# A change to a kernel

A Trainium2 kernel in raw Bass. Each change is traced through the code before it is run; then its result is given, and at the end why.

## The inputs

From the reference program:

~~~python
D_MODEL = 1024
BATCH = 1
SEQ = 256
DEPTH = 1
A_HEADS = 4
A_HEAD_DIM = 128
A_WIDTH = A_HEADS * A_HEAD_DIM
A_CHUNK = 128
B_WIDTH = 512
B_KERNEL = 31
C_HEADS = 8
C_NOPE = 64
C_ROPE = 32
C_QK_DIM = C_NOPE + C_ROPE
C_VDIM = 64
C_Q_RANK = 384
C_KV_RANK = 256
Q_BLOCK = 128
ROPE_THETA = 10000.0
N_BRANCHES = 3
N_EXPERTS = 16
EXPERT_FF = 1536
CAPACITY_FACTOR = 2
EPS = 1e-6
IN_SIZES = (
    A_WIDTH,
    A_WIDTH,
    A_WIDTH,
    A_WIDTH,
    4 * A_HEADS,
    2 * B_WIDTH,
    C_Q_RANK,
    C_KV_RANK,
    C_ROPE,
    N_BRANCHES * D_MODEL,
)
IN_WIDTH = int(sum(IN_SIZES))
IN_OFFSETS = tuple(int(o) for o in np.cumsum(IN_SIZES)[:-1])
GDN_HEADS = 4
GDN_DK = 128
GDN_DV = 128
HG_HEADS = 4
HG_DK = 128
HG_DV = 128
GDN_QK = GDN_HEADS * GDN_DK
GDN_V = GDN_HEADS * GDN_DV
HG_K = HG_HEADS * HG_DK
HG_V = HG_HEADS * HG_DV
D_MIX = GDN_V + HG_V
D_IN = 2 * GDN_QK + 2 * GDN_V + 2 * GDN_HEADS + 2 * HG_K + 2 * HG_V
CONV_K = 4
CHUNK = 64
N_EXPERTS_2 = 64
TOP_K = 8
def setup_inputs(seed=0):
    out = dict(first_inputs(seed))
    for name, value in second_inputs(seed + 1).items():
        if name != "x":
            out[name + "_2"] = value
    return out
def setup_inputs(seed=0):
    import zlib
    import numpy as np
    out = dict(_drawn_inputs(seed))
    spreads = {}
    factors = {'conv_ln_b': 8.355,
     'cq_norm_g': 6.627,
     'ckv_norm_g': 3.955,
     'q_norm_g': 7.836,
     'k_norm_g': 4.671,
     'norm1_w_2': 3.488,
     'gdn_norm_w_2': 23.901,
     'hg_lb_2': 4.297,
     'hg_norm_w_2': 21.193,
     'final_norm_w_2': 8.706,
     'a_norm_g': 7.57,
     'conv_b': 5.151,
     'conv_ln_g': 8.0,
     'ffn_norm_g': 5.501,
     'norm2_w_2': 7.29,
     'router_bias_2': 5.324}
    for name, (base, spread) in spreads.items():
        noise = np.random.default_rng([zlib.crc32(name.encode()), seed]).standard_normal(out[name].shape)
        drawn = base * np.exp(spread * noise) if base else spread * noise
        out[name] = __import__('jax').numpy.asarray(drawn.astype(out[name].dtype))
    for name, factor in factors.items():
        out[name] = (out[name] * factor).astype(out[name].dtype)
    return out
~~~

## The kernel

This version passes the check below. Parts that the changes do not touch are left out, as marked.

~~~python
from contextlib import ExitStack
import numpy as np
import concourse.bass as bass
from concourse import mybir
from concourse.alu_op_type import AluOpType as ALU
F32 = mybir.dt.float32
F32R = mybir.dt.float32r
ACT = mybir.ActivationFunctionType
AX = mybir.AxisListType
P = 128
S = 256
TT = S // P
D = 1024
KD = D // P
# ... lines 15 to 23 left out
def slot_of(n):
    if n < N_MIX1:
        return n % MIX1_SLOTS
    if n in ASIDE:
        return SLOTS + ASIDE.index(n)
# ... lines 29 to 40 left out
AH, AD = 4, 128
# ... lines 42 to 44 left out
E1, FF, CAP = 16, 1536, 32
GH, HH = 4, 4
CONV2 = 4
E2, DE, NG2, TOPG, TOPK = 64, 256, 8, 4, 8
ROUTE_SCALE = 2.5
LEVELS = 7
# ... lines 51 to 63 stand in the diff
    out = wide[:2]
    for i in range(14):
        out += [mixed[i], wide[i + 2]]
    return out + mixed[14:]
GROUPS = slot_groups()
N_GROUPS = len(GROUPS)
# ... lines 70 to 74 left out
VEC = dict(mix_g=8, conv_w=124, conv_b=4, ln_g=4, ln_b=4, a_g=4, cq_g=3, ckv_g=2, qn_g=96, kn_g=96,
           b_i=1, b_f=1, ffn_g=8, router=128, c=8, b_ada=48, n1w=8, conv2_w=48, a_log=1, dt=1, og=8,
           lb0=4, lb1=4, n2w=8, router2=512, rbias=64)
CST = dict(ident=128, ones=128, eps=1, row=1, tri=128, mmask=768, levels=LEVELS * 128, iota=32, gbefore=64,
# ... lines 79 to 88 left out
def build(nc, x_in, stream_in, experts_in, vec_in, cst_in, finw_in, out, order, e1_groups=E1 // 4):
    ctx = ExitStack()
    with ctx:
# ... lines 92 to 94 left out
        def sem(name):
            if name not in sems:
                sems[name] = ctx.enter_context(nc.semaphore(name))
            return sems[name]
# ... lines 99 to 105 left out
        xnT = sb("xnT", KD * S).ap().rearrange("p (k s) -> p k s", k=KD)
# ... lines 107 to 112 left out
        bank = [ctx.enter_context(nc.psum_tensor(f"bank{i}", [P, 512], F32)).ap() for i in range(8)]
# ... lines 114 to 116 left out
        def C(name, a=0, b=None):
            lo, hi = COFF[name]
            return cst[:, lo + a:(hi if b is None else lo + b)]
        ident, ones, tri = C("ident"), C("ones"), C("tri")
        def cols(base, at, *dims):
            n = int(np.prod(dims))
            v = base[:, at:at + n]
            if len(dims) == 2:
                v = v.rearrange("p (a b) -> p a b", a=dims[0])
            if len(dims) == 3:
                v = v.rearrange("p (a b c) -> p a b c", a=dims[0], b=dims[1])
            if len(dims) == 4:
                v = v.rearrange("p (a b c d) -> p a b c d", a=dims[0], b=dims[1], c=dims[2])
            return v
        def spread(v, n):
            return v.unsqueeze(2).to_broadcast([v.shape[0], v.shape[1], n])
        def repeated(v, n):
            return v.unsqueeze(1).to_broadcast([v.shape[0], n, v.shape[1]])
# ... lines 135 to 137 left out
        numbers = ctx.enter_context(nc.sbuf_tensor("numbers", [P, 2 * P], mybir.dt.uint32)).ap()
# ... lines 139 to 158 left out
            def mark(self, ins):
                ins.then_inc(self.s, 1)
                self.n += 1
                return self.n
            def settle(self, n=None):
                self.eng.wait_ge(self.s, self.n if n is None else n)
            def link(self, ins):
                self.mark(ins)
                self.settle()
        landed = [sem(f"landed{i}") for i in range(SLOTS)] + [sem("landed_extra")] * EXTRA
        piece_used = sem("piece_used")
# ... lines 170 to 227 left out
        ones_row = C("ones", 0, 1).to_broadcast([P, S])
# ... lines 229 to 307 left out
        hid2 = [work[:, w0 + DE * i:w0 + DE * (i + 1)] for i in range(2)]
        w0 += 2 * DE
        hid2T = [cols(work, w0 + DE * i, 2, P) for i in range(2)]
# ... lines 311 to 313 left out
        posT, gateT = work[0:E2, w0:w0 + S], work[0:E2, w0 + S:w0 + 2 * S]
# ... lines 315 to 319 left out
        mask2 = cols(work, w0, TT, E2)
# ... lines 321 to 323 left out
        keys, taken = work[:, w0:w0 + E2], work[:, w0 + E2:w0 + 2 * E2]
        w0 += 2 * E2
        NS = N_EXPERT_SLOTS
        slot_key, slot_owner, slot_left, slot_is = (work[:, w0 + NS * i:w0 + NS * (i + 1)] for i in range(4))
        w0 += 4 * NS
        place, slot_gate = cols(work, w0, TT, NS), cols(work, w0 + TT * NS, TT, NS)
# ... lines 330 to 333 left out
        owner, fetched = numbers[:, 0:NS], numbers[:, NS:2 * NS]
        H_BANK, Y_BANK, T_BANK, G_BANK = bank[0:4]
        y_acc = [[bank[4 + 2 * t + half] for half in range(2)] for t in range(TT)]
# ... lines 337 to 340 left out
        score, sel, msel, chosen = (cols(work, r0 + 128 * i, TT, E2) for i in range(4))
# ... lines 342 to 349 left out
        def _(pe):
# ... lines 351 to 355 left out
            def release(ins, name=None):
                ins.then_inc(piece_used, 1)
# ... lines 358 to 705 left out
            def gate_up(n, it, e, i):
# ... lines 707 to 717 left out
                for p in range(12):
# ... lines 719 to 725 left out
                    last.then_inc(piece_used, 1)
# ... lines 727 to 734 left out
            def down(n, it, e, j):
                pe.wait_ge(sem("hiddenT_ready"), e + 1)
                for q in range(6):
# ... lines 738 to 745 left out
                    last.then_inc(piece_used, 1)
# ... lines 747 to 792 left out
            def weighted_keys(n):
                if n:
                    pe.wait_ge(sem("level_ready"), n)
                kk, qq = (hk, hq) if n == 0 else (hK, hQ)
# ... lines 797 to 962 left out
            for g in range(4):
                ps = fill(f"gate_rows{g}")
                for i in range(4):
                    j = 32 + 4 * g + i
                    last = pe.matmul(ps[:, i * P:(i + 1) * P], modc[:, j:j + 1].to_broadcast([P, P]), ident,
# ... lines 968 to 984 left out
            for k in range(KD):
                j = k % 2
                last = pe.matmul(ps[E2 * j:E2 * (j + 1), 0:S], V("router2", k * E2, (k + 1) * E2), xnT[:, k, :],
# ... lines 988 to 991 left out
            for t in range(TT):
                last = pe.matmul(ps[:, t * E2:(t + 1) * E2], logit2_parts[:, t * P:(t + 1) * P], by_expert2,
                                 start=True, stop=True)
            complete(last, "router2")
            drain_banks()
            first2 = len(order)
            def next_piece(n):
# ... lines 999 to 1049 stand in the diff
                if g < N_GROUPS:
                    n = len(GROUPS[g][1])
                    ups[g] = [[at + part * n + i for i in range(n)] for part in range(2)]
                    at += 2 * n
                if g:
                    n = len(GROUPS[g - 1][1])
                    downs[g - 1] = [at + i for i in range(n)]
                    at += n
            def gather(b, q, out_):
                pe.wait_ge(sem("onehot2_ready"), b + 1)
                for kk in range(2):
                    k = 2 * q + kk
                    for t in range(TT):
                        for part in (x_high, x_low):
                            last = pe.matmul(out_[:, kk * S:(kk + 1) * S], part[:, t, k * P:(k + 1) * P],
                                             onehot2[b % 2][:, t, :], start=(t == 0 and part is x_high),
                                             stop=(t == TT - 1 and part is x_low))
                last.then_inc(sem("gathered"), 1)
            def turn_weighted(g):
                pe.wait_ge(sem("weighted2_ready"), g + 1)
                for t in range(TT):
                    last = pe.transpose(T_BANK[:, S + t * P:S + (t + 1) * P], weighted2[g % 2][:, t, :], ident)
                return last
            def gate_up2(g):
                width, slots = GROUPS[g]
                pe.wait_ge(sem("xg2_by_act"), 2 * (g // 2 + 1))
                pe.wait_ge(sem("xg2_by_dve"), 2 * (g // 2 + 1))
                for part in range(2):
                    w = [cols(next_piece(n), 0, 4, 2 * DE) for n in ups[g][part]]
                    for kk in range(4):
                        k = 4 * part + kk
                        for i in range(len(slots)):
                            c = P * (g % 2) + width * i
                            last = pe.matmul(H_BANK[width * i:width * (i + 1), :], xg2[g // 2 % 2][:, k, c:c + width],
                                             w[i][:, kk, :], start=(k == 0), stop=(k == KD - 1))
                            if kk == 3:
                                last.then_inc(piece_used, 1)
            def down2(g, half):
                width, slots = GROUPS[g]
                w = [cols(next_piece(n), 0, 2, D) for n in downs[g]]
                for f in range(2):
                    for i in range(len(slots)):
                        last = pe.matmul(Y_BANK[width * i:width * (i + 1), :],
                                         hid2T[g % 2][:, f, width * i:width * (i + 1)],
                                         w[i][:, f, half * 512:(half + 1) * 512], start=(f == 0), stop=(f == 1))
                        if f and half:
                            last.then_inc(piece_used, 1)
                if half == 0:
                    last.then_inc(sem("y_full"), 1)
            def scatter(g):
                pe.wait_ge(sem("oneT_ready"), g + 1)
                for half in range(2):
                    pe.wait_ge(sem("y_low_ready"), 2 * g + half + 1)
                    for t in range(TT):
                        for y in (y_high, y_low):
                            last = pe.matmul(y_acc[t][half], oneT[g % 3][:, t, :], y[:, half * 512:(half + 1) * 512],
# ... lines 1106 to 1148 stand in the diff
            def inverse_root(out_, in_, n):
                steps.link(act.activation(out_, in_, ACT.Ln, scale=1.0 / n,
                                          bias=C("eps")[0:in_.shape[0]]))
                return act.activation(out_, out_, ACT.Exp, scale=-0.5)
            def square_sums(n, updates=0):
                for t in range(TT):
# ... lines 1155 to 1159 left out
                inverse_root(rstd, sq_sum, D).then_inc(sem("rstd_ready"), 1)
# ... lines 1161 to 1177 left out
            inverse_root(rstd, sq_sum, D).then_inc(sem("rstd_ready"), 1)
# ... lines 1179 to 1181 left out
            for k in range(4, KD):
                ins = act.activation(xnT[:, k, 0:P], held("xT01")[:, (k - 4) * P:(k - 3) * P], ACT.Copy,
                                     scale=V("mix_g", k, k + 1))
            ins.then_inc(emptied("xT01"), 1)
            def mix_high(i):
                if i < len(by_parts):
                    n = order.index(by_parts[i])
                    act.wait_ge(landed[slot_of(n)], 16 * landings(n))
                    if i >= 3:
                        act.wait_ge(piece_used, order.index(by_parts[i - 3]) + 1)
# ... lines 1192 to 1195 left out
            act.activation(x1_high, xnT, ACT.Copy).then_inc(sem("factor_high"), 1)
# ... lines 1197 to 1377 left out
            for q in range(2, 4):
                act.wait_ge(piece_used, order.index(f"wo{q - 2}") + 1)
# ... lines 1380 to 1387 left out
            inverse_root(rstd, sq_sum, D).then_inc(sem("rstd_ready"), 1)
# ... lines 1389 to 1409 left out
            def gate_of(it, j):
                done = first1 + 12 if j == 0 else it * 72 + (first1 + 6 + 18 * j)
                act.wait_ge(piece_used, done)
# ... lines 1413 to 1416 left out
            def outputs_of(it, last_group):
                act.wait_ge(piece_used, it * 72 + (first1 + (72 if last_group else 84)))
# ... lines 1419 to 1443 left out
            def read(name, out_, width=512, func=ACT.Copy, **kw):
                act.wait_ge(*full(name))
                n = out_.shape[0]
                act.activation(out_, held(name)[0:n, 0:width], func, **kw).then_inc(emptied(name), 1)
# ... lines 1448 to 1471 left out
            def split2_high(i):
                n = order.index(by_parts2[i])
                act.wait_ge(landed[slot_of(n)], 16 * landings(n))
                if i >= 2:
                    act.wait_ge(piece_used, order.index(by_parts2[i - 2]) + 1)
                act.activation(part2_high[i % 2], ring[slot_of(n)].ap(), ACT.Copy).then_inc(sem("w_high"), 1)
            act.wait_ge(sem("xnT_ready"), 4)
            act.activation(x2_high, xnT, ACT.Copy).then_inc(sem("factor_high"), 1)
# ... lines 1480 to 1576 left out
            for n in range(1, LEVELS):
# ... lines 1578 to 1596 left out
                else:
                    for i in {4: [0], 5: [1], 6: [2, 3]}[n]:
                        act.wait_ge(piece_used, N_PIECES + i - SLOTS + 1)
# ... lines 1600 to 1614 left out
            first2 = order.index("sha")
# ... lines 1616 to 1625 left out
            modulated_rest("xW")
            tokens2_high(1)
            act.preload_act_table_set("sigmoid_and_others")
            act.wait_ge(*full("router2"))
            act.activation(wide(score), held("router2")[:, 0:TT * E2],
                           ACT.Sigmoid).then_inc(emptied("router2"), 1)
# ... lines 1632 to 1648 stand in the diff
                    k = 2 * q + i
                    ins = act.activation(xg2[b % 2][:, k, :], in_[:, i * S:(i + 1) * S], ACT.Identity,
                                         scale=scol1[:, k:k + 1], bias=modc[:, 16 + k:17 + k])
                ins.then_inc(sem("xg2_by_act"), 1)
            def gates_of(g):
                act.activation(gate_junk, T_BANK[:, S:2 * S], ACT.Copy,
                               accum_out=place_gate[:, g:g + 1]).then_inc(sem("place_gate_ready"), 1)
            def y_of(g, half):
                act.wait_ge(sem("y_full") if half == 0 else piece_used,
                            g + 1 if half == 0 else first2 + 3 + used_after_down(g))
                if g:
# ... lines 1660 to 1667 stand in the diff
                b, q = g // 2 + 1, 2 * (g % 2)
                if g < N_GROUPS:
                    act.wait_ge(piece_used, first2 + 3 + used_after_up(g))
# ... lines 1671 to 1685 stand in the diff
            for t in range(TT):
                act.wait_ge(sem("x_updated"), 2 * TT + t + 1)
                steps.link(act.activation(xn_t[:, t, :], x_t[:, t, :], ACT.Square,
                                          accum_out=sq_sum[:, t:t + 1]))
                inverse_root(rstd[:, t:t + 1], sq_sum[:, t:t + 1], D).then_inc(sem("rstd_ready"), 1)
        @block.vector
        def _(dve):
            steps = Steps(dve, sem("vector_steps"))
            tt, ts, stt = dve.tensor_tensor, dve.tensor_scalar, dve.scalar_tensor_tensor
# ... lines 1695 to 1701 left out
            def scale_x(n):
                dve.wait_ge(sem("rstd_ready"), n)
                for t in range(TT):
                    ts(xn_t[:, t, :], x_t[:, t, :], rstd[:, t:t + 1], None, ALU.mult).then_inc(sem("x_normed"), 1)
            scale_x(1)
            for t, half in ((0, 0), (1, 0), (1, 1)):
                dve.wait_ge(*full(f"xT{t}{half}"))
                tt(xnT[:, 4 * half:4 * half + 4, t * P:(t + 1) * P], cols(held(f"xT{t}{half}"), 0, 4, P),
# ... lines 1710 to 1712 left out
            by_32 = ident.rearrange("p (a b) -> p a b", b=32)[:, :, 0]
            dve.tensor_reduce(quarters, by_32, AX.X, ALU.add).then_inc(sem("c_ready"), 1)
            dve.wait_ge(sem("factor_high"), 1)
            tt(x1_low, xnT, x1_high, ALU.subtract).then_inc(sem("factor_low"), 1)
            def mix_rest(i):
                n = order.index(by_parts[i])
                dve.wait_ge(sem("w_high"), i + 1)
                tt(ring_r[slot_of(n)].ap(), ring[slot_of(n)].ap(), part_high[i % 3],
                   ALU.subtract).then_inc(sem("w_rest"), 1)
# ... lines 1722 to 1727 left out
            stt(rows[4], rows[1], -1.0, rows[1], ALU.mult, ALU.max).then_inc(sem("forget_abs"), 1)
# ... lines 1729 to 1911 left out
            def factor_low(name, low, whole, high):
                dve.wait_ge(sem("factor_high"), split_factor(name))
                tt(low, whole, high, ALU.subtract).then_inc(sem("factor_low"), 1)
# ... lines 1915 to 1917 left out
            def weights_rest(name, high):
                n = order.index(name)
                dve.wait_ge(sem("w_high"), split_weights(name))
                tt(ring_r[slot_of(n)].ap(), ring[slot_of(n)].ap(), high, ALU.subtract).then_inc(sem("w_rest"), 1)
# ... lines 1922 to 1963 left out
            def tokens_low(t):
                dve.wait_ge(sem("xn_high_ready"), t + 1)
                stt(xn_low[:, t, :], x_t[:, t, :], rstd[:, t:t + 1], xn_high[:, t, :], ALU.mult,
                    ALU.subtract).then_inc(sem("xn_low_ready"), 1)
# ... lines 1968 to 2010 left out
            def hiddenT_of(it, j):
                dve.wait_ge(sem("hidden_turned"), it * 4 + (j + 1))
                dve.wait_ge(piece_used, it * 72 + (first1 + 12 + 18 * (j - 1)))
# ... lines 2014 to 2051 left out
            tt(lb, V("lb0"), V("lb1"), ALU.subtract).then_inc(sem("lb_diff"), 1)
# ... lines 2053 to 2063 left out
            ts(oml, lb, -1.0, 1.0, ALU.mult, ALU.add).then_inc(sem("oml_ready"), 1)
            dve.wait_ge(*was_emptied("rows2"))
            stt(grow[2], grow[1], -1.0, grow[1], ALU.mult, ALU.max).then_inc(sem("decay_abs"), 1)
# ... lines 2067 to 2108 left out
            def add_level(n):
                for i in range(2):
                    dve.wait_ge(*full(f"hl{n}{i}"))
                    at = AT[:, 4 * i:4 * i + 4, :]
                    mask = ident if n == 0 else C("levels", (n - 2) * P, (n - 1) * P)
# ... lines 2114 to 2182 left out
            for h in range(GH):
                dve.wait_ge(*full(f"kk{h}"))
# ... lines 2185 to 2188 left out
                dve.nop().then_inc(emptied(f"kk{h}"), 1)
# ... lines 2190 to 2194 left out
            for i in range(2):
                h4 = slice(4 * i, 4 * i + 4)
                steps.settle()
                tt(Ui[:, h4, :], repeated(ident, 4), Lm[:, h4, :], ALU.subtract).then_inc(sem("U_ready"), 1)
            dve.wait_ge(sem("U_ready"), 2)
            for n in range(1, LEVELS):
# ... lines 2201 to 2210 left out
                if n < LEVELS - 1:
                    for i in range(2):
                        h4 = slice(4 * i, 4 * i + 4)
                        dve.wait_ge(*full(f"TX{n}{i}"))
                        tt(Ti[:, h4, :], Ti[:, h4, :], cols(held(f"TX{n}{i}"), 0, 4, P),
                           ALU.subtract).then_inc(emptied(f"TX{n}{i}"), 1)
# ... lines 2217 to 2255 left out
            for t in range(TT):
# ... lines 2257 to 2269 left out
                tt(oT2a_low[:, t], oT2a[:, t], oT2a_high[:, t], ALU.subtract).then_inc(sem("factor_low"), 1)
            first2 = order.index("sha")
# ... lines 2272 to 2286 left out
            def tokens2_low(t):
                dve.wait_ge(sem("x_high_ready"), t + 1)
                tt(x_low[:, t, :], xn_t[:, t, :], x_high[:, t, :], ALU.subtract).then_inc(sem("x_low_ready"), 1)
# ... lines 2290 to 2303 left out
            steps.link(tt(cmpb, other, own, ALU.is_equal))
            before = C("gbefore").rearrange("p (a b) -> p a b", a=NG2)
# ... lines 2306 to 2310 left out
            steps.link(ts(rank, rank, TOPG - 0.5, None, ALU.is_lt))
# ... lines 2312 to 2314 left out
            steps.link(ts(rank, rank, -1.0, 1e30, ALU.add, ALU.mult))
            steps.link(tt(by_group(msel), by_group(msel), in_group, ALU.add))
            for t in range(TT):
                steps.link(dve.max(top8[:, t, :], msel[:, t, :]))
                steps.link(dve.match_replace(chosen[:, t, :], top8[:, t, :], msel[:, t, :], -3e30))
            ts(wide(mask2), wide(chosen), -2e30, None, ALU.is_lt).then_inc(sem("routed"), 1)
            dve.wait_ge(sem("routed"), ROUTED["mask"])
            steps.link(tt(chosen, mask2, score, ALU.mult))
            steps.link(dve.tensor_reduce(wsum, chosen, AX.X, ALU.add))
            steps.link(dve.reciprocal(wsum, wsum))
            for t in range(TT):
                steps.mark(ts(chosen[:, t, :], chosen[:, t, :], wsum[:, t:t + 1], ROUTE_SCALE, ALU.mult,
                              ALU.mult))
            steps.settle()
            dve.nop().then_inc(sem("routed"), 1)
            dve.wait_ge(sem("tabled"), TABLED["counts"])
            stt(keys, T_BANK[:, 0:E2], float(E2), last_first, ALU.mult,
                ALU.add).then_inc(sem("routed"), 1)
            dve.wait_ge(sem("routed"), ROUTED["keys"])
            def shared_hidden(t):
# ... lines 2335 to 2369 stand in the diff
            def onehot_of(b):
                for g in (2 * b, 2 * b + 1):
                    width, slots = GROUPS[g]
                    n, s0 = len(slots), slots[0]
                    for t in range(TT):
                        out_ = onehot2[b % 2][:, t, P * (g % 2):P * (g % 2 + 1)]
                        if n == 2:
                            ins = tt(out_.rearrange("p (s c) -> p s c", s=n), repeated(count_up[:, 0:width], n),
                                     spread(place[:, t, s0:s0 + n], width), ALU.is_equal)
                        else:
                            count = count_up[:, 0:width].unsqueeze(1).unsqueeze(1).to_broadcast([P, 2, 2, width])
                            ins = tt(out_.rearrange("p (a s c) -> p a s c", a=2, s=2), count,
                                     of_mixed(place, t, s0, width), ALU.is_equal)
                ins.then_inc(sem("onehot2_ready"), 1)
            def weighted_of(g):
# ... lines 2385 to 2391 stand in the diff
                        ins = tt(weighted2[g % 2][:, t, :].rearrange("p (s c) -> p s c", s=n),
                                 in_.rearrange("p (s c) -> p s c", s=n),
                                 spread(slot_gate[:, t, s0:s0 + n], width), ALU.mult)
                    else:
                        ins = tt(weighted2[g % 2][:, t, :].rearrange("p (a s c) -> p a s c", a=2, s=2),
                                 in_.rearrange("p (a s c) -> p a s c", a=2, s=2),
                                 of_mixed(slot_gate, t, s0, width), ALU.mult)
                ins.then_inc(sem("weighted2_ready"), 1)
            def evacuate(b, q, in_):
                dve.wait_ge(sem("gathered"), 4 * b + q + 1)
                for i in range(2):
                    k = 2 * q + i
                    ins = ts(xg2[b % 2][:, k, :], in_[:, i * S:(i + 1) * S], scol1[:, k:k + 1],
                             modc[:, 16 + k:17 + k], ALU.mult, ALU.add)
                ins.then_inc(sem("xg2_by_dve"), 1)
            def oneT_of(g):
                dve.wait_ge(sem("place_gate_ready"), g + 1)
                if g:
                    dve.wait_ge(sem("hiddenT2_ready"), TT + g)
                if g >= 3:
                    dve.wait_ge(sem("scattered2"), g - 2)
                ts(oneT[g % 3], cols(T_BANK, S, TT, P), 0.0, None, ALU.is_gt).then_inc(sem("oneT_ready"), 1)
            def y_rest_of(g, half):
# ... lines 2415 to 2426 stand in the diff
                if g < N_GROUPS:
                    dve.wait_ge(sem("silu2"), TT + g + 1)
                    dve.wait_ge(sem("place_gate_ready"), g + 1)
                    if g > 1:
                        dve.wait_ge(sem("turned2"), TT + g)
                    stt(hid2[g % 2], silu2[g % 2], place_gate[:, g:g + 1], H_BANK[:, DE:2 * DE], ALU.mult,
# ... lines 2433 to 2443 stand in the diff
                if g + 2 < N_GROUPS:
                    weighted_of(g + 2)
            dve.wait_ge(sem("scattered2"), N_GROUPS)
            for t in range(TT):
                for n in range(2):
                    v, y = x_t[:, t, n * 512:(n + 1) * 512], ytmp[n]
                    steps.link(tt(y, y_acc[t][n], gmod[:, D + n * 512:D + (n + 1) * 512], ALU.mult))
# ... lines 2451 to 2453 left out
            for t in range(TT):
                dve.wait_ge(sem("rstd_ready"), 4 + t + 1)
                stt(xn_t[:, t, :], x_t[:, t, :], rstd[:, t:t + 1], finw, ALU.mult,
                    ALU.mult).then_inc(sem("out_ready"), 1)
        @block.gpsimd
        def _(pool):
            for k in range(KD):
                pool.wait_ge(*was_emptied(f"xg_first{k}"))
            first1 = order.index("e0gu0")
            def load_tokens(it, j):
                pool.wait_ge(piece_used, it * 72 + max(first1 + 6 + 18 * (j - 2), first1 + 12 if j == 2 else 1))
# ... lines 2465 to 2500 left out
        def _(sp):
# ... lines 2502 to 2506 left out
            for n in range(N_MIX1):
                if n == MIX1_SLOTS:
                    sp.dma_start(cst[:, CN_FIRST:], cst_in[:, CN_FIRST:]).then_inc(constants_landed, 16)
                if n >= MIX1_SLOTS:
                    sp.wait_ge(piece_used, n + 1 - MIX1_SLOTS)
                sp.dma_start(ring[slot_of(n)].ap(), stream_in[n]).then_inc(landed[slot_of(n)], 16)
            landing = [n for n in range(N_MIX1, n_pieces) if n not in ASIDE]
            for m, n in enumerate(landing[:SLOTS]):
                if m < 5:
                    sp.wait_ge(piece_used, N_MIX1 - 9 + m + 1)
                elif m < 8:
                    sp.wait_ge(sem("merged_ready"), 4)
                else:
                    sp.wait_ge(piece_used, N_MIX1 - 4 + (m - 8) + 1)
# ... lines 2521 to 2527 left out
            for m, n in enumerate(landing[SLOTS:3 * SLOTS]):
                sp.wait_ge(piece_used, landing[m] + 1)
                sp.dma_start(ring[slot_of(n)].ap(), stream_in[n]).then_inc(landed[slot_of(n)], 16)
            full_rounds = len(landing) // SLOTS
            with sp.Fori(3, full_rounds) as i:
                for m in range(SLOTS):
                    sp.wait_ge(piece_used, i * SLOTS + (N_MIX1 + EXTRA + m + 1 - SLOTS))
                    sp.dma_start(ring[LATER[m]].ap(), stream_in[i * SLOTS + (N_MIX1 + EXTRA + m)]
                                 ).then_inc(landed[LATER[m]], 16)
            for n in range(N_MIX1 + EXTRA + full_rounds * SLOTS, n_pieces):
                sp.wait_ge(piece_used, n + 1 - SLOTS)
                sp.dma_start(ring[slot_of(n)].ap(), stream_in[n]).then_inc(landed[slot_of(n)], 16)
            def expert_piece(n, s, part):
                e = sp.value_load(fetched[0:1, s:s + 1], min_val=0, max_val=2 * E2 - 1)
                sp.wait_ge(piece_used, n + 1 - SLOTS)
                sp.dma_start(ring[slot_of(n)].ap(), experts_in[(e % E2) * 3 + part],
                             cond=e < E2).then_inc(landed[slot_of(n)], 16)
            sp.wait_ge(piece_used, order.index("wp1") + 1)
            stages = 0
            n = n_pieces
            for g in range(N_GROUPS + 1):
                if g < N_GROUPS:
                    slots = GROUPS[g][1]
# ... lines 2551 to 2576 left out
    def put_k(name, w, width=S):
# ... lines 2578 to 2595 left out
    for half in range(2):
# ... lines 2597 to 2604 left out
        for half in range(2):
# ... lines 2606 to 2670 left out
def constants():
# ... lines 2672 to 2676 left out
    mask = np.concatenate([tri, one, tri, tri.T, one, tri.T], 1) * f(AD ** -0.5)
# ... lines 2678 to 2682 left out
    vals = dict(ident=np.eye(P, dtype=f), ones=one, tri=tri, mmask=mask, levels=np.concatenate(levels, 1),
# ... lines 2684 to 2686 left out
                row=i.astype(f).reshape(P, 1))
# ... lines 2688 to 2715 left out
~~~

## The check

Each version is built for the chip and then run in the instruction-level simulator with its race detector on. The run must end, and the outputs must be finite and agree with the reference within bounds. A version can fail by a data race, a semaphore race, a deadlock, NaN or inf, wrong values, a read of memory that it has not written, or a refusal by the build. The simulator fills memory that was never written with NaN and refuses most reads of bytes that still belong to an earlier tile.

## Change 1, to the kernel above

~~~diff
--- before.py
+++ after.py
@@ -51,13 +51,14 @@
 WIDTHS = [P // 2] * 4 + [P // 4] * 8
 N_EXPERT_SLOTS = 8 * len(WIDTHS)
 KNOWN = [8, 32, N_EXPERT_SLOTS]
+NF = KNOWN[0]
 FAR = 512.0
 WP_ORDER = (2, 3, 0, 1)
 NORMED = dict(xT=0, xV=1, xW=2)
 GATES_BY_ACT = dict(decay_rate=1, lb=2, keep=3, query=4, log_keep=5, decay_log=6)
 BRANCHES = dict(conv_done=1, heads_roped=2, memory_normed=3, conv_out=4)
-ROUTED = dict(mask=1, gates=2, keys=3, slots=4)
-TABLED = dict(counts=1, mask=2, gates=3, places=4, slot_gates=5)
+ROUTED = dict(mask=1, gates=2, keys=3, first_slots=4, slots=5)
+TABLED = dict(counts=1, mask=2, gates=3, first_places=4, first_gates=5, places=6, slot_gates=7)
 def slot_groups():
     wide = [(P // 2, [2 * i, 2 * i + 1]) for i in range(16)]
     mixed = [(P // 4, [32 + 2 * i, 33 + 2 * i, 64 + 2 * i, 65 + 2 * i]) for i in range(16)]
@@ -999,51 +1000,40 @@
                 pe.wait_ge(landed[slot_of(n)], 16 * landings(n))
                 return ring[slot_of(n)].ap()
             order.extend(["sha", "shb", "shd"])
-            for part in range(2):
-                w = cols(next_piece(first2 + part), 0, 4, 2 * DE)
-                for t in range(TT):
-                    for kk in range(4):
-                        k = 4 * part + kk
-                        last = pe.matmul((H_BANK, Y_BANK)[t], xnT[:, k, t * P:(t + 1) * P], w[:, kk, :],
-                                         start=(k == 0), stop=(k == KD - 1))
-                    if part and t == 0:
-                        last.then_inc(sem("shared_up"), 1)
-                last.then_inc(piece_used, 1)
-                if part == 0:
-                    pe.wait_ge(sem("routed"), ROUTED["mask"])
-                    for t in range(TT):
-                        last = pe.matmul(T_BANK[:, 0:E2], ones, mask2[:, t, :], start=(t == 0), stop=(t == TT - 1))
-                    last.then_inc(sem("tabled"), 1)
-                    for t in range(TT):
-                        last = pe.transpose(G_BANK[0:E2, t * P:(t + 1) * P], mask2[:, t, :], ident)
-                    last.then_inc(sem("tabled"), 1)
+            def shared_up(part, w, t, first, last):
+                for kk in range(first, last):
+                    k = 4 * part + kk
+                    ins = pe.matmul((H_BANK, Y_BANK)[t], xnT[:, k, t * P:(t + 1) * P], w[:, kk, :],
+                                    start=(k == 0), stop=(k == KD - 1))
+                return ins
+            def tables(pos_out, gate_out, first, last):
+                for v, ps in ((posT, pos_out), (gateT, gate_out)):
+                    for u in range(TT):
+                        table = pe.matmul(ps[:, u, :], v[:, u * P:(u + 1) * P], slot_is[0:E2, first:last],
+                                          start=True, stop=True)
+                    table.then_inc(sem("tabled"), 1)
+            w = cols(next_piece(first2), 0, 4, 2 * DE)
+            for t in range(TT):
+                last = shared_up(0, w, t, 0, 4)
+            last.then_inc(piece_used, 1)
+            pe.wait_ge(sem("routed"), ROUTED["mask"])
+            for t in range(TT):
+                last = pe.matmul(T_BANK[:, 0:E2], ones, mask2[:, t, :], start=(t == 0), stop=(t == TT - 1))
+            last.then_inc(sem("tabled"), 1)
+            for t in range(TT):
+                last = pe.transpose(G_BANK[0:E2, t * P:(t + 1) * P], mask2[:, t, :], ident)
+            last.then_inc(sem("tabled"), 1)
             pe.wait_ge(sem("routed"), ROUTED["gates"])
             for t in range(TT):
                 last = pe.transpose(G_BANK[0:E2, S + t * P:S + (t + 1) * P], chosen[:, t, :], ident)
             last.then_inc(sem("tabled"), 1)
-            pe.wait_ge(sem("routed"), ROUTED["keys"])
-            for t in range(TT):
-                pe.wait_ge(sem("hidden2_ready"), t + 1)
-                for f in range(2):
-                    last = pe.transpose(T_BANK[:, t * DE + f * P:t * DE + (f + 1) * P],
-                                        hid2[t][:, f * P:(f + 1) * P], ident)
-            last.then_inc(sem("turned2"), TT)
-            w = cols(next_piece(first2 + 2), 0, 2, D)
-            for t in range(TT):
-                pe.wait_ge(sem("hiddenT2_ready"), t + 1)
-                for half in range(2):
-                    for f in range(2):
-                        last = pe.matmul(y_acc[t][half], hid2T[t][:, f, :], w[:, f, half * 512:(half + 1) * 512],
-                                         start=(f == 0), stop=False)
-                if t == 0:
-                    pe.wait_ge(sem("routed"), ROUTED["slots"])
-                    pe.wait_ge(sem("hiddenT2_ready"), TT)
-                    for v, ps in ((posT, G_BANK), (gateT, T_BANK)):
-                        for u in range(TT):
-                            table = pe.matmul(ps[:, u * NS:(u + 1) * NS], v[:, u * P:(u + 1) * P], slot_is[0:E2],
-                                              start=True, stop=True)
-                        table.then_inc(sem("tabled"), 1)
-            last.then_inc(piece_used, 1)
+            w = cols(next_piece(first2 + 1), 0, 4, 2 * DE)
+            shared_up(1, w, 0, 0, 4).then_inc(sem("shared_up"), 1)
+            shared_up(1, w, 1, 0, 2)
+            pe.wait_ge(sem("routed"), ROUTED["first_slots"])
+            pe.wait_ge(sem("slot_gate_ready"), 1)
+            tables(cols(T_BANK, E2, TT, NF), cols(T_BANK, E2 + TT * NF, TT, NF), 0, NF)
+            shared_up(1, w, 1, 2, 4).then_inc(piece_used, 1)
             ups, downs = {}, {}
             at = first2 + 3
             for g in range(N_GROUPS + 1):
@@ -1106,43 +1096,73 @@
                                              start=False, stop=(g == N_GROUPS - 1 and y is y_low))
                 last.then_inc(sem("scattered2"), 1)
             pe.wait_ge(sem("x_low_ready"), TT)
-            for q in range(4):
-                if q >= 2:
-                    pe.wait_ge(sem("xg2_by_act" if q == 2 else "xg2_by_dve"), 1)
-                gather(0, q, G_BANK if q % 2 == 0 else Y_BANK)
+            gather(0, 0, G_BANK)
+            pe.wait_ge(sem("slot_gate_ready"), 2)
+            for t in range(TT):
+                pe.wait_ge(sem("hidden2_ready"), t + 1)
+                for f in range(2):
+                    last = pe.transpose(T_BANK[:, t * DE + f * P:t * DE + (f + 1) * P],
+                                        hid2[t][:, f * P:(f + 1) * P], ident)
+            last.then_inc(sem("turned2"), TT)
+            gather(0, 1, Y_BANK)
+            pe.wait_ge(sem("xg2_by_act"), 1)
+            gather(0, 2, G_BANK)
+            pe.wait_ge(sem("xg2_by_dve"), 1)
+            gather(0, 3, Y_BANK)
+            w = cols(next_piece(first2 + 2), 0, 2, D)
+            for t in range(TT):
+                pe.wait_ge(sem("hiddenT2_ready"), t + 1)
+                for half in range(2):
+                    for f in range(2):
+                        last = pe.matmul(y_acc[t][half], hid2T[t][:, f, :], w[:, f, half * 512:(half + 1) * 512],
+                                         start=(f == 0), stop=False)
+            last.then_inc(piece_used, 1)
             turn_weighted(0).then_inc(sem("turned2"), 1)
-            for g in range(N_GROUPS + 1):
+            def turn_group(g):
+                pe.wait_ge(sem("hidden2_ready"), TT + g + 1)
+                pe.wait_ge(sem("oneT_ready"), g + 1)
+                if g:
+                    pe.wait_ge(sem("hiddenT2_ready"), TT + g)
+                for f in range(2):
+                    last = pe.transpose(T_BANK[:, f * P:(f + 1) * P], hid2[g % 2][:, f * P:(f + 1) * P], ident)
+                if g + 1 < N_GROUPS:
+                    last = turn_weighted(g + 1)
+                last.then_inc(sem("turned2"), 1)
+            def gather_behind(b, q):
+                if q % 2 == 0:
+                    pe.wait_ge(sem("xg2_by_dve"), 2 * b + q // 2)
+                else:
+                    pe.wait_ge(sem("xg2_by_act"), 2 * b + q // 2 + 1)
+                gather(b, q, G_BANK)
+            gate_up2(0)
+            pe.wait_ge(sem("routed"), ROUTED["slots"])
+            tables(cols(G_BANK, 0, TT, NS - NF), cols(G_BANK, S, TT, NS - NF), NF, NS)
+            turn_group(0)
+            for g in range(1, N_GROUPS + 1):
                 b, q = g // 2 + 1, 2 * (g % 2)
                 if g < N_GROUPS:
-                    if g:
-                        pe.wait_ge(sem("hidden2_ready"), TT + g)
+                    pe.wait_ge(sem("hidden2_ready"), TT + g)
                     gate_up2(g)
-                if g:
-                    pe.wait_ge(sem("hiddenT2_ready"), TT + g)
-                    if g > 1:
-                        pe.wait_ge(sem("y_low_ready"), 2 * (g - 1))
-                    down2(g - 1, 0)
+                if g == 1:
+                    pe.wait_ge(sem("slot_gate_ready"), 3)
+                    gather_behind(1, 0)
+                pe.wait_ge(sem("hiddenT2_ready"), TT + g)
+                if g > 1:
+                    pe.wait_ge(sem("y_low_ready"), 2 * (g - 1))
+                down2(g - 1, 0)
+                if g == 1:
+                    gather_behind(1, 1)
+                elif 2 * b < N_GROUPS:
+                    gather_behind(b, q)
+                if g < N_GROUPS:
+                    turn_group(g)
+                if g == 1:
+                    gather_behind(1, 2)
+                pe.wait_ge(sem("y_low_ready"), 2 * g - 1)
+                down2(g - 1, 1)
                 if 2 * b < N_GROUPS:
-                    pe.wait_ge(sem("xg2_by_dve"), 2 * b + q // 2)
-                    gather(b, q, G_BANK)
-                if g < N_GROUPS:
-                    pe.wait_ge(sem("hidden2_ready"), TT + g + 1)
-                    pe.wait_ge(sem("oneT_ready"), g + 1)
-                    if g:
-                        pe.wait_ge(sem("hiddenT2_ready"), TT + g)
-                    for f in range(2):
-                        last = pe.transpose(T_BANK[:, f * P:(f + 1) * P], hid2[g % 2][:, f * P:(f + 1) * P], ident)
-                    if g + 1 < N_GROUPS:
-                        last = turn_weighted(g + 1)
-                    last.then_inc(sem("turned2"), 1)
-                if g:
-                    pe.wait_ge(sem("y_low_ready"), 2 * g - 1)
-                    down2(g - 1, 1)
-                if 2 * b < N_GROUPS:
-                    pe.wait_ge(sem("xg2_by_act"), 2 * b + q // 2 + 1)
-                    gather(b, q + 1, G_BANK)
-                if g:
-                    scatter(g - 1)
+                    gather_behind(b, q + 1)
+                scatter(g - 1)
         @block.scalar
         def _(act):
             steps = Steps(act, sem("scalar_steps"))
@@ -1632,17 +1652,17 @@
             act.wait_ge(*was_emptied("router2"))
             act.nop().then_inc(sem("scores_ready"), 1)
             act.preload_act_table_set("silu_and_others")
-            for t in range(TT):
-                if t == 0:
-                    act.wait_ge(sem("shared_up"), 1)
-                else:
-                    act.wait_ge(piece_used, first2 + 2)
+            act.wait_ge(sem("tabled"), TABLED["gates"])
+            act.activation(gateT, G_BANK[0:E2, S:2 * S], ACT.Copy).then_inc(sem("slot_gate_ready"), 1)
+            def shared_silu(t):
                 act.activation(silu2[t], (H_BANK, Y_BANK)[t][:, 0:DE], ACT.Silu).then_inc(sem("silu2"), 1)
-            for t in range(TT):
-                act.wait_ge(sem("turned2"), TT)
-                act.activation(hid2T[t], cols(T_BANK, t * DE, 2, P), ACT.Copy).then_inc(sem("hiddenT2_ready"), 1)
-            act.wait_ge(sem("tabled"), TABLED["slot_gates"])
-            act.activation(slot_gate, cols(T_BANK, 0, TT, NS), ACT.Copy).then_inc(sem("slot_gate_ready"), 1)
+            act.wait_ge(sem("shared_up"), 1)
+            shared_silu(0)
+            act.wait_ge(sem("tabled"), TABLED["first_gates"])
+            act.activation(slot_gate[:, :, 0:NF], cols(T_BANK, E2 + TT * NF, TT, NF),
+                           ACT.Copy).then_inc(sem("slot_gate_ready"), 1)
+            act.wait_ge(piece_used, first2 + 2)
+            shared_silu(1)
             def evacuate(b, q, in_):
                 act.wait_ge(sem("gathered"), 4 * b + q + 1)
                 for i in range(2):
@@ -1660,8 +1680,11 @@
                     act.wait_ge(sem("scattered2"), g)
                 act.activation(y_high[:, half * 512:(half + 1) * 512], Y_BANK,
                                ACT.Copy).then_inc(sem("y_high_ready"), 1)
-            for q in (0, 2):
-                evacuate(0, q, G_BANK)
+            evacuate(0, 0, G_BANK)
+            act.wait_ge(sem("turned2"), TT)
+            for t in range(TT):
+                act.activation(hid2T[t], cols(T_BANK, t * DE, 2, P), ACT.Copy).then_inc(sem("hiddenT2_ready"), 1)
+            evacuate(0, 2, G_BANK)
             act.wait_ge(sem("turned2"), TT + 1)
             gates_of(0)
             for g in range(N_GROUPS + 1):
@@ -1671,15 +1694,23 @@
                     if g > 1:
                         act.wait_ge(sem("hidden2_ready"), TT + g - 1)
                     act.activation(silu2[g % 2], H_BANK[:, 0:DE], ACT.Silu).then_inc(sem("silu2"), 1)
+                if g == 0:
+                    act.wait_ge(sem("tabled"), TABLED["slot_gates"])
+                    act.activation(slot_gate[:, :, NF:], cols(G_BANK, S, TT, NS - NF),
+                                   ACT.Copy).then_inc(sem("slot_gate_ready"), 1)
+                if g == 1:
+                    evacuate(1, 0, G_BANK)
                 if g:
                     y_of(g - 1, 0)
-                if 2 * b < N_GROUPS:
+                if g > 1 and 2 * b < N_GROUPS:
                     evacuate(b, q, G_BANK)
                 if g < N_GROUPS:
                     act.wait_ge(sem("turned2"), TT + g + 2)
                     act.activation(hid2T[g % 2], cols(T_BANK, 0, 2, P), ACT.Copy).then_inc(sem("hiddenT2_ready"), 1)
                     if g + 1 < N_GROUPS:
                         gates_of(g + 1)
+                if g == 1:
+                    evacuate(1, 2, G_BANK)
                 if g:
                     y_of(g - 1, 1)
             act.preload_act_table_set("natural_log_exp_and_others")
@@ -2335,35 +2366,26 @@
                 dve.wait_ge(sem("silu2"), t + 1)
                 tt(hid2[t], silu2[t], (H_BANK, Y_BANK)[t][:, DE:2 * DE],
                    ALU.mult).then_inc(sem("hidden2_ready"), 1)
-            def positions():
-                dve.wait_ge(sem("tabled"), TABLED["gates"])
-                steps.link(dve.tensor_tensor_scan(posT, ones_row[0:E2], G_BANK[0:E2, 0:S], 0.0, ALU.mult, ALU.add))
-                steps.mark(stt(posT, G_BANK[0:E2, 0:S], -FAR, posT, ALU.mult, ALU.add))
-                steps.mark(dve.tensor_copy(gateT, G_BANK[0:E2, S:2 * S]))
+            def take(i):
+                top = slot_key[:, 8 * i:8 * i + 8]
+                steps.link(dve.max(top, keys))
+                steps.link(ts(taken, keys, top[:, 7:8], float(E2 * WIDTHS[i]), ALU.is_ge, ALU.mult))
+                steps.link(tt(keys, keys, taken, ALU.subtract))
             def fetch(stage):
                 a, b = ([0] + KNOWN)[stage], KNOWN[stage]
+                steps.mark(ts(owner[:, a:b], slot_key[:, a:b], float(2 ** 16), None, ALU.add))
                 steps.link(ts(taken[:, 0:b - a], slot_key[:, a:b], float(E2), float(E2), ALU.is_lt, ALU.mult))
-                dve.wait_ge(sem("owners_found"), b // 8)
+                steps.link(ts(owner[:, a:b], owner[:, a:b], E2 - 1, E2 - 1, ALU.bitwise_and, ALU.bitwise_xor))
                 tt(fetched[:, a:b], taken[:, 0:b - a], owner[:, a:b], ALU.add).then_inc(sem("owners_known"), 1)
-            for i, width in enumerate(WIDTHS):
-                top = slot_key[:, 8 * i:8 * i + 8]
-                steps.link(dve.max(top, keys))
-                dve.max_index(owner[:, 8 * i:8 * i + 8], top, keys).then_inc(sem("owners_found"), 1)
-                steps.link(ts(taken, keys, top[:, 7:8], float(E2 * width), ALU.is_ge, ALU.mult))
-                dve.wait_ge(sem("owners_found"), i + 1)
-                steps.link(tt(keys, keys, taken, ALU.subtract))
-                if 8 * (i + 1) in KNOWN:
-                    fetch(KNOWN.index(8 * (i + 1)))
-                if i in (6, 8):
-                    shared_hidden((i - 6) // 2)
-            steps.link(dve.tensor_copy(slot_owner, owner))
-            positions()
-            steps.mark(ts(slot_is, slot_owner, C("row"), None, ALU.is_equal))
-            steps.link(tt(slot_left, slot_key, slot_owner, ALU.add))
-            dve.nop().then_inc(sem("routed"), 1)
-            steps.link(ts(slot_left, slot_left, 1.0 / E2, 1.0 - FAR - (E2 - 1.0) / E2, ALU.mult, ALU.add))
-            dve.wait_ge(sem("tabled"), TABLED["places"])
-            steps.link(tt(place, repeated(slot_left, TT), cols(G_BANK, 0, TT, NS), ALU.subtract))
+            def slots_of(a, b):
+                steps.link(dve.tensor_copy(slot_owner[:, a:b], owner[:, a:b]))
+                steps.mark(ts(slot_is[:, a:b], slot_owner[:, a:b], C("row"), None, ALU.is_equal))
+                steps.link(tt(slot_left[:, a:b], slot_key[:, a:b], slot_owner[:, a:b], ALU.add))
+                dve.nop().then_inc(sem("routed"), 1)
+                steps.link(ts(slot_left[:, a:b], slot_left[:, a:b], 1.0 / E2, 1.0 - FAR - (E2 - 1.0) / E2,
+                              ALU.mult, ALU.add))
+            def places_of(a, b, in_):
+                steps.link(tt(place[:, :, a:b], repeated(slot_left[:, a:b], TT), in_, ALU.subtract))
             def of_mixed(v, t, s0, width):
                 halves = v[:, t, P // 4:].rearrange("p (a s) -> p a s", a=2)
                 return halves[:, :, s0 - 32:s0 - 30].unsqueeze(3).to_broadcast([P, 2, 2, width])
@@ -2385,7 +2407,7 @@
                 width, slots = GROUPS[g]
                 n, s0 = len(slots), slots[0]
                 dve.wait_ge(sem("onehot2_ready"), g // 2 + 1)
-                dve.wait_ge(sem("slot_gate_ready"), 1)
+                dve.wait_ge(sem("slot_gate_ready"), 2 if g < 2 else 3)
                 for t in range(TT):
                     in_ = onehot2[g // 2 % 2][:, t, P * (g % 2):P * (g % 2 + 1)]
                     if n == 2:
@@ -2415,12 +2437,31 @@
                 dve.wait_ge(sem("y_high_ready"), 2 * g + half + 1)
                 c = slice(half * 512, (half + 1) * 512)
                 tt(y_low[:, c], Y_BANK, y_high[:, c], ALU.subtract).then_inc(sem("y_low_ready"), 1)
+            take(0)
+            fetch(0)
+            dve.wait_ge(sem("tabled"), TABLED["mask"])
+            steps.link(dve.tensor_tensor_scan(posT, ones_row[0:E2], G_BANK[0:E2, 0:S], 0.0, ALU.mult, ALU.add))
+            steps.mark(stt(posT, G_BANK[0:E2, 0:S], -FAR, posT, ALU.mult, ALU.add))
+            slots_of(0, NF)
+            take(1)
+            dve.wait_ge(sem("tabled"), TABLED["first_places"])
+            places_of(0, NF, cols(T_BANK, E2, TT, NF))
             onehot_of(0)
+            shared_hidden(0)
+            take(2)
+            shared_hidden(1)
+            take(3)
+            fetch(1)
             weighted_of(0)
             evacuate(0, 1, Y_BANK)
+            for i in (4, 5):
+                take(i)
+            evacuate(0, 3, Y_BANK)
             weighted_of(1)
-            evacuate(0, 3, Y_BANK)
-            onehot_of(1)
+            for i in range(6, len(WIDTHS)):
+                take(i)
+            fetch(2)
+            slots_of(NF, NS)
             oneT_of(0)
             for g in range(N_GROUPS + 1):
                 b, q = g // 2 + 1, 2 * (g % 2)
@@ -2433,11 +2474,17 @@
                         ALU.mult).then_inc(sem("hidden2_ready"), 1)
                 if g:
                     y_rest_of(g - 1, 0)
+                if g == 1:
+                    evacuate(1, 1, G_BANK)
                 if g + 1 < N_GROUPS:
                     oneT_of(g + 1)
+                if g == 0:
+                    dve.wait_ge(sem("tabled"), TABLED["places"])
+                    places_of(NF, NS, cols(G_BANK, 0, TT, NS - NF))
+                    onehot_of(1)
                 if g:
                     y_rest_of(g - 1, 1)
-                if 2 * b < N_GROUPS:
+                if g and 2 * b < N_GROUPS:
                     evacuate(b, q + 1, G_BANK)
                 if g % 2 and 2 * (b + 1) < N_GROUPS:
                     onehot_of(b + 1)
~~~

### Trace

1. Hunks in order.
- Constants: `NF = 8`; `ROUTED` gains `first_slots=4` (`slots=5`); `TABLED` gains `first_places=4`, `first_gates=5` (`places=6`, `slot_gates=7`). `NS` is 96.
- PE front: `shared_up` split; `tables` for slots 0:8 write T_BANK columns 64:80 and 80:96; new waits on `routed`, `slot_gate_ready`.
- PE groups: hid2 transposes and shared down move behind `gather(0, 0)`; second `tables` writes G_BANK 0:176 and 256:432; block 1 gathers all move to g = 1.
- ACT front: takes over the `gateT` copy; copies `slot_gate[:, :, 0:NF]` from T_BANK.
- ACT: `hid2T` copies sit between the two evacuations.
- ACT loop: second `slot_gate` copy at g = 0; `evacuate(1, 0)`, `evacuate(1, 2)` at g = 1.
- DVE: `take`, `fetch` (owner from key bits, `max_index` and `owners_found` gone), `slots_of`, `places_of`.
- DVE `weighted_of`: wait value 2 or 3.
- DVE order rewritten; loop gains `evacuate(1, 1)` and `onehot_of(1)`.

2. Semaphore counts. `tabled` by PE: counts 1, mask 2, gates 3, first tables 4 and 5, second tables 6 and 7; this matches `TABLED`. `routed` by DVE: 1, 2, 3, `slots_of(0, NF)` 4, `slots_of(NF, NS)` 5. `slot_gate_ready` by ACT: gateT 1, first gates 2, rest 3. `piece_used` still rises once each for sha, shb, shd, and shd comes before `gate_up2(0)`. `owners_known` rises three times as before. All counts agree.

3. T_BANK around the first tables. PE writes 64:80, increments `tabled` to 4, writes 80:96, increments to 5. The DVE read of `T_BANK[:, 0:E2]` for keys ends at `routed` 3, before PE's wait `ROUTED["first_slots"]`, so that read is closed.
The new readers are two:
- DVE: `dve.wait_ge(sem("tabled"), TABLED["first_places"])`, then `places_of(0, NF, cols(T_BANK, E2, TT, NF))` reads T_BANK 64:80.
- ACT: `act.wait_ge(sem("tabled"), TABLED["first_gates"])`, then reads T_BANK 80:96.

Is the DVE read, released at 4, ordered against PE's two gate matmuls into 80:96 of the same bank? DVE's waits since `slots_of`: `steps` links in `take(1)` and `tabled` ≥ 4. None names 5, `slot_gate_ready` or any later PE mark. PE has no wait between the two tables. All 128 partitions are written and read, so the quadrants are the same. Is the DVE read ordered against the ACT read? ACT waits only on `shared_up` and `tabled`; DVE waits on nothing from ACT between `posT` and `places_of`. Both pairs are unordered.
In the old code places went to G_BANK and gates to T_BANK, so each reader had a bank of its own. The Trainium skill, "PSUM — Partial Sum Buffer", states that two engines on one bank and quadrant collide even at disjoint columns, reads against reads included. This is a bank conflict.

4. G_BANK earlier on, in time order. DVE now waits `TABLED["mask"]` (2) and runs `tensor_tensor_scan` and `stt` on `G_BANK[0:E2, 0:S]`. The removed `positions()` waited `TABLED["gates"]` (3). PE transposes `chosen` into `G_BANK[0:E2, S + t * P:...]` after `routed` ≥ 2 and marks 3. DVE has passed `TABLED["mask"]` at most, so nothing orders the scan after those transposes. ACT's new `act.activation(gateT, G_BANK[0:E2, S:2 * S], ...)` waits `tabled` ≥ 3 alone and is unordered against the DVE scan and `stt`. Partitions 0:64 in all three: quadrants 0 and 1 of bank 3. In time PE's transposes likely finish during `take(0)`, but no semaphore says so. A second bank conflict, met before the one in step 3.

5. G_BANK second tables. PE writes 0:176 (`tabled` 6), then 256:432 (7). ACT reads 256:432 at 7; DVE reads 0:176 at 6, after its g = 0 `stt`, which follows `silu2` 3. ACT's copy comes right after that silu and DVE's `places_of(NF, NS, ...)` waits on no mark of it: a third unordered pair in one bank.
Then PE at g = 1: `pe.wait_ge(sem("slot_gate_ready"), 3)`, `gather_behind(1, 0)` writes G_BANK 0:512. Is DVE's read of 0:176 done? `gather` waits `onehot2_ready` ≥ 2, raised by `onehot_of(1)` after the linked `places_of`. That overwrite is closed. The write of the tables after `evacuate(0, 2, G_BANK)` is closed by `gate_up2(0)` waiting `xg2_by_act` ≥ 2.

6. `gather(0, 0, G_BANK)` against the earlier G_BANK readers: the gateT copy is covered by `slot_gate_ready` ≥ 1, the scan and `stt` by `routed` ≥ 4, whose nop follows a `steps.link` that settles all marks. `gather(0, 1, Y_BANK)` follows `hidden2_ready` ≥ 2, raised by the last Y_BANK reader. hid2 transposes into T_BANK 0:512 follow `slot_gate_ready` ≥ 2 and, through `onehot2_ready` ≥ 1, `places_of`. `turn_weighted(0)` follows `hiddenT2_ready` ≥ 2. These hold.

7. Block 1 gathers, g = 1. `gather_behind(1, 0)` waits `xg2_by_dve` 2; (1, 1) waits `xg2_by_act` 3; (1, 2) waits `xg2_by_dve` 3; (1, 3) waits `xg2_by_act` 4. Each names the evacuation of the previous gather. g = 2: b = 2, q = 0 waits `xg2_by_dve` 4, the mark of `evacuate(1, 3)`. g = 31: b = 16, 2b = 32 is not below `N_GROUPS` = 32, so no gather.

8. Deadlock? DVE `shared_hidden(1)` needs `silu2` 2, which needs `piece_used` first2 + 2, raised after the first tables; those need `routed` 4, given earlier. `weighted_of(0)` needs `slot_gate_ready` 2 only. PE second tables need `routed` 5; DVE reaches it after `evacuate(0, 3)`, needing `gathered` 4, which PE gives earlier. At g = 1 DVE runs `y_rest_of(0, 0)`, `evacuate(1, 1)`, `oneT_of(2)`; `oneT_of(2)` needs `gates_of(2)`, after `turn_group(1)`, which needs `oneT_ready` 2 from g = 0. `y_rest_of(0, 1)` needs `down2(0, 1)`, after `gather_behind(1, 2)`, whose `xg2_by_dve` 3 is already given. `weighted_of(2)` at g = 0 needs `slot_gate_ready` 3, given at ACT g = 0. SP's staged waits are left out. No cycle appears.

9. `fetch` values. From `slot_left = (key + owner)/64 + ... - 63/64`, a key is count·64 + 63 − e, if `last_first` (left out) is 63 − e. Adding 65536, a multiple of 64, keeps negative keys positive and exact in fp32; the store into uint32 `owner` gives an integer. `& 63` yields 63 − e and `^ 63` yields e. The link after the mark settles both before the bitwise op. Whether the builder accepts those integer immediates is not printed; the Trainium skill does not say. `take` has dropped `max_index` and the `owners_found` wait, which guarded it. `onehot_of(0)` uses slots 0 to 3, inside 0:8.

10. Weighing. Counts, values and progress hold. Three places leave two engines on one PSUM bank and quadrant with no semaphore path between them, at disjoint columns. The missing order exists on every schedule, so it ranks above a possible refusal of the bitwise `ts`. First met should be G_BANK in step 4 (DVE scan at `tabled` 2 against PE's transposes and ACT's gateT copy), then T_BANK in step 3. A pass would need the detector to go by bytes alone. The forecast is a PSUM bank conflict, reported as a data race.

Verdict before the run: it fails with a data race (chance of passing: 30 in 100).

### Result

The version failed with a data race.

~~~text
PsumBankConflict: PSUM bank conflict (core 0): DVE READ(bank3) and the earlier PE WRITE(bank3) both use PSUM bank 3, partitions 0-31, and nothing orders them: the earlier instruction is PE instruction #3822 and engine DVE is only synchronized with PE instructions through #3820.
Prior Instruction I-4485 :  PE Matmult out=[dt.float32@bank3_set+384:[[512, 64], [1, 128]]] in=[dt.float32@cst_set:[[2210, 128], [1, 128]], dt.float32@work_set+14528:[[16500, 128], [1, 64]]] start_tensor_calc=True stop_tensor_calc=True is_transpose=True tile_size=(128, 64) tile_position=(0, 0)  update:S[tabled]++1
Current Instruction I-10615 : DVE TensorScalarPtr wait:S[tabled]>=2 out=[dt.float32@work_set+12032:[[16500, 64], [1, 256]]] in=[dt.float32@cst_set+128:[[2210, 64], [0, 256]], 0, dt.float32@bank3_set:[[512, 64], [1, 256]]] op0=AluOpType.mult reverse0=False op1=AluOpType.add reverse1=False apply_transpose=False is_tensor_scalar_addr=False is_scalar_tensor_tensor=True is_tensor_tensor_scan=True negate_second_output=False  update:S[vector_steps]++1
~~~

## Trying a fix

Step 4 found this fault: DVE at `tabled` 2 reads bank3, G_BANK, beside PE's `chosen` transpose, #3822, with order through #3820. ACT's `gateT` copy needs ordering too. Step 3's T_BANK pairs need the same cure; step 5's are ordered by `place_gate_ready` 2 in `oneT_of(1)`.

~~~diff
--- before.py
+++ after.py
@@ -2440,10 +2440,10 @@
             take(0)
             fetch(0)
-            dve.wait_ge(sem("tabled"), TABLED["mask"])
+            dve.wait_ge(sem("slot_gate_ready"), 1)
             steps.link(dve.tensor_tensor_scan(posT, ones_row[0:E2], G_BANK[0:E2, 0:S], 0.0, ALU.mult, ALU.add))
             steps.mark(stt(posT, G_BANK[0:E2, 0:S], -FAR, posT, ALU.mult, ALU.add))
             slots_of(0, NF)
             take(1)
-            dve.wait_ge(sem("tabled"), TABLED["first_places"])
+            dve.wait_ge(sem("slot_gate_ready"), 2)
             places_of(0, NF, cols(T_BANK, E2, TT, NF))
             onehot_of(0)
~~~

ACT raises `slot_gate_ready` to 1 after `tabled` 3 and its `gateT` copy, and to 2 after `tabled` 5 and its T_BANK copy, so both DVE reads follow PE's writes and ACT's reads. No cycle appears: mark 1 needs only `routed` 2, and mark 2 needs `routed` 4, given before the second wait. No count changes. The risk is a hidden fault later, in left-out buffer overlaps or SP's staged waits. Chance of passing: 80 in 100.

The patched version passed the check.

The pass confirms that both new waits build, run and agree with the reference; it was not run on a chip. The patch cures the fault and gives up the early scan: DVE now waits for the `gateT` copy. The second wait was not tested alone. "mark 1 needs only `routed` 2" is false: PE's `next_piece(first2)` also waits for a landed piece before `tabled` reaches 3. No other printed place needs mending.

## Why change 1 failed

The Trainium skill, "PSUM — Partial Sum Buffer", gives the deciding rule: two engines on one bank and quadrant collide, whatever the columns. A chip raises a collision error and can return wrong reads when the two overlap; whether they overlap in this schedule is not run. Before the change, `positions()` waited `TABLED["gates"]`, and DVE copied `gateT` itself.

The trace in hindsight. Step 5 calls DVE's `places_of(NF, NS, ...)` and ACT's second `slot_gate` copy an unordered pair, but `oneT_of(1)` comes between: its wait for `place_gate_ready` ≥ 2 is met by `gates_of(1)`, which ACT issues after the copy. Step 10's three places are therefore two. Step 4 decided the case, and step 10 ranked its pair first. The conflict of step 3 was not reported, as the run stopped earlier; the patched version orders it with the wait for `slot_gate_ready` 2. The runs settle two doubts: the build accepts the bitwise `ts`, and for two engines in PSUM the detector goes by bank and quadrant, not by bytes. Step 9 rested on the left-out `last_first` and step 8 on SP's left-out waits; the patched version leaves `fetch` and SP as they were, and its pass shows right values and no deadlock in the simulator.

To carry over. When a change lowers a wait on a PSUM access, hands an access to another engine, or puts a second result into a bank, list every access to that bank and quadrant, not only to those columns, and find a semaphore path between each two accesses that come from different engines.
